# A change to a kernel

A Trainium2 kernel in raw Bass. Each change is traced through the code before it is run; then its result is given, and at the end why.

## The inputs

From the reference program:

~~~python
D_MODEL = 1024
BATCH = 1
SEQ = 256
DEPTH = 1
DEC_BATCH = 1
DEC_SEQ = 64
PAST_LEN = 512
CHUNK = 64
N_META = 16
Q_BLOCK = 128
M_HEADS = 4
M_DK = D_MODEL // M_HEADS
M_DV = D_MODEL // M_HEADS
M_QK = M_HEADS * M_DK
M_V = M_HEADS * M_DV
CONV_W = 4
A_HEADS = 8
NOPE_DIM = 128
ROPE_DIM = 64
V_HEAD = 128
Q_LORA = 3 * D_MODEL // 8
KV_LORA = D_MODEL // 4
ROPE_THETA = 10000.0
ATTN_SCALE = (NOPE_DIM + ROPE_DIM) ** -0.5
N_EXPERTS = 32
TOP_K = 4
D_FF = D_MODEL
SWIGLU_LIMIT = 7.0
SWIGLU_ALPHA = 1.702
MOE_BLOCK = 128
EPS = 1e-6
IN_SIZES = (2 * M_QK, M_V, M_V, M_HEADS, M_HEADS, Q_LORA, KV_LORA, ROPE_DIM, D_MODEL, D_MODEL)
IN_SPLITS = tuple(int(s) for s in np.cumsum(IN_SIZES)[:-1])
D_IN = int(sum(IN_SIZES))
kernel_name = 'hybrid_mlstm_mla_moe_stream_step'
~~~

The reference program's inputs, by name, type and shape:

~~~text
x_prompt: float32 [1, 256, 1024]
x_sample: float32 [1, 64, 1024]
cache_kv_latent: float32 [1, 1, 512, 256]
cache_k_rope: float32 [1, 1, 512, 64]
state_mlstm_C: float32 [1, 1, 4, 256, 256]
state_mlstm_n: float32 [1, 1, 4, 256]
state_mlstm_m: float32 [1, 1, 4]
state_conv: float32 [1, 1, 3, 2048]
meta_tokens: float32 [16, 1024]
g_mix_norm: float32 [1, 1024]
w_in: float32 [1, 1024, 6856]
b_if: float32 [1, 8]
w_conv: float32 [1, 4, 2048]
b_conv: float32 [1, 2048]
g_mh_norm: float32 [1, 1024]
w_proj_a: float32 [1, 1024, 1024]
g_q_norm: float32 [1, 384]
g_kv_norm: float32 [1, 256]
w_uq: float32 [1, 384, 1536]
w_uk: float32 [1, 256, 8, 128]
w_uv: float32 [1, 256, 8, 128]
w_proj_b: float32 [1, 1024, 1024]
w_out: float32 [1, 1024, 1024]
g_ffn_norm: float32 [1, 1024]
w_router: float32 [1, 1024, 32]
b_router: float32 [1, 32]
w_gate_up: float32 [1, 32, 1024, 2048]
b_gate_up: float32 [1, 32, 2048]
w_down: float32 [1, 32, 1024, 1024]
b_down: float32 [1, 32, 1024]
g_final_norm: float32 [1024]
~~~

## The kernel

This version passes the check below. Parts that the changes do not touch are left out, as marked.

~~~python
import concourse.bass as bass
import numpy as np
from concourse import mybir
from contextlib import ExitStack
F32 = mybir.dt.float32
I32 = mybir.dt.int32
U32 = mybir.dt.uint32
ALU = mybir.AluOpType
ACT = mybir.ActivationFunctionType
AX = mybir.AxisListType
D = 1024
KD = D // 128
TS, TM, TX = 64, 16, 256
TP = TM + TX
NT = TS + TP
# ... lines 16 to 18 left out
KEYS = [(64, 128), (192, 128), (320, 16), (0, 64)]
# ... lines 20 to 36 left out
def constants():
# ... lines 38 to 45 left out
    pos = np.concatenate([TM + PAST + np.arange(TS), np.arange(TP)]).astype(np.float32)
# ... lines 47 to 52 left out
    for c0, n in CHUNKS:
# ... lines 54 to 68 left out
                               np.where(p % BLK, 2 * NT, NT - 1)], axis=1))
    return c
PANELS = [("ifq", 0), ("kv", 1), ("uq0", 2), ("ukuv", 3), ("qk0", 0), ("qk1", 1), ("qk2", 0), ("uq1", 2), ("qk3", 1),
          ("v0", 0), ("v1", 1), ("g2", 2), ("o0", 0), ("o1", 1), ("pb0", 0), ("g3", 1), ("pb1", 2), ("g0", 0), ("pa0", 1),
          ("g1", 2), ("pa1", 0), ("wo0", 1), ("wo1", 2)]
SLOT = 4096
UPSLOT, DNSLOT = [4, 5, 3, 0], [1, 2]
def by_chunk(pair, h, src):
    return [(pair[:, TS * h:TS * h + TS], src[:, 0:TS]),
            (pair[:, 2 * TS + TM * h:2 * TS + TM * h + TM], src[:, TS:TS + TM]),
            (pair[:, 2 * (TS + TM):2 * NT].rearrange("p (c h t) -> p c h t", c=4, h=2)[:, :, h, :],
             src[:, TS + TM:NT].rearrange("p (c t) -> p c t", c=4))]
FILL_AT = {"q": 0, "ql": 1, 0: 2, 3: 3, 5: 4, 6: 5}
FILL_MLA = [("qk", n) for n in range(1, 16)] + [("v", n) for n in range(8)]
def mla_fill(hp, at):
    n = 6 * hp + FILL_AT[at] if at in FILL_AT else len(FILL_MLA)
    return FILL_MLA[n] if n < len(FILL_MLA) else None
def mlstm_fill(c, s):
    if c < 2:
        return ("o", 4 * c + s)
    n = 2 * (c - 2) + s // 2
    return ("yb", n) if s % 2 else ("g", 8 + n)
UPD = [0, 4, 1, 5, 2, 6, 3, 7]
def at_heads(g, m):
    return slice(64 * g, 64 * g + m)
def both_heads(m):
    return [slice(0, 128)] if m == 64 else [at_heads(0, m), at_heads(1, m)]
def job_list():
    j = [("vecT",), ("convT",)]
    j += [("xT", t, s) for t in range(3) for s in range(2)]
    j += [("cq", 0), ("igfr",), ("cq", 1), ("cq", 2)]
    j += [("ckv", 0), ("ckv", 1)] + [("cacheT", t) for t in range(4)] + [("ssq",), ("ssk",), ("krs",)]
    j += [("qk", 0)]
    for hp in range(4):
# ... lines 103 to 125 stand in the diff
        j += [("num", c, p) for p in range(2)]
        j += [mlstm_fill(c, 1)]
        j += [("upd", c, i) for i in UPD]
        j += [mlstm_fill(c, 2), mlstm_fill(c, 3)]
        if c in (0, 5):
            j += [("nT", c)]
        if c:
            j += [("hT", c - 1)]
    j += [("hT", 5), ("g", 0), ("g", 1)]
    for n in range(8):
        j += [("ya", n)] + ([("g", n + 2)] if n < 6 else [])
    for t in range(3):
        j += [("out", t, 0)] + [("x2T", t - 1, s) for s in range(2) if t] + [("out", t, 1)]
        j += [("lg", t - 1)] if t else []
    j += [("pos",), ("cntT",), ("x2T", 2, 0), ("x2T", 2, 1), ("lg", 2), ("pend",), ("tab",), ("be",), ("gT",)]
    return j
JOBS = job_list()
JOB = {name: n for n, name in enumerate(JOBS)}
assert len(JOB) == len(JOBS)
def qcol(col):
    return col if col < TS else col + 3
def build(nc, i, o, x_rows_dram, y_rows_dram):
    with ExitStack() as ctx:
        def sb(name, shape, dt=F32):
            return ctx.enter_context(nc.sbuf_tensor(name, shape, dt))
        def sem(name):
            return ctx.enter_context(nc.semaphore(name))
        ring = sb("ring", [128, 6 * SLOT])
        r_xt = sb("r_xt", [128, KD * NT])
        r_o = sb("r_o", [128, KD * NT])
        r_kv = sb("r_kv", [128, 3968])
        r_qk = sb("r_qk", [128, 16 * (NT + 3)])
        r_v = sb("r_v", [128, KD * NT])
        r_c = sb("r_c", [128, 4112])
# ... lines 160 to 196 left out
        kvrow = r3(r_kv[:, 2016:3296], 4)
# ... lines 198 to 299 left out
        def bank(name):
            return banks[JOB[name] % 8]
        def filled(eng, *name):
            n = JOB[name]
            eng.wait_ge(bank_full[n % 8], n // 8 + 1)
        def taken(eng, *name):
            n = JOB[name]
            eng.wait_ge(bank_free[n % 8], n // 8 + 1)
# ... lines 308 to 310 left out
        ld_cache, ld_x1, ld_C, stored_kv = sem("ld_cache"), sem("ld_x1"), sem("ld_C"), sem("stored_kv")
# ... lines 312 to 314 left out
        (rms_v, rms_s, xn_ready, cq_ready, kv_ready, kr_ready, low_v, low_s, conv_done, sig_ready, qk_ready,
         tail_done, pad_set, ones_set, n_set, lg_d, lg_a, gates_x, gates4, wprev_ready, e_ready, q_scaled, hs_v, hs_s,
         hn_ready, q_ready, pmax, pnorm, mix_a, x1_ss, x1_v, x1_s, x2_ready, chosen_set, gate_x, gate_e, moe_tab,
         stored, stored_c) = map(sem, (
             "rms_v", "rms_s", "xn_ready", "cq_ready", "kv_ready", "kr_ready", "low_v", "low_s", "conv_done",
# ... lines 320 to 351 left out
        for name, p in PANELS:
# ... lines 353 to 356 left out
            elif name[:2] in sq_w:
# ... lines 358 to 360 left out
            elif name[:2] == "uq":
# ... lines 362 to 378 left out
        def _(sp):
# ... lines 380 to 484 left out
            for r in range(4):
# ... lines 486 to 489 left out
                for t, (c0, m) in enumerate(ROWS):
                    sp.dma_start(y_turn(t, r), y_rows_dram[8 * c0:8 * c0 + 8 * m, :].rearrange("(t h) d -> t (h d)", h=8)[
                        :, 1024 * r:1024 * r + 1024]).then_inc(fin_y[3 * r + t], 16)
            for t in range(3):
# ... lines 494 to 497 left out
                elif t == 1:
# ... lines 499 to 503 left out
        def _(pe):
# ... lines 505 to 511 left out
            def group(out, pairs, **kw):
                for n, (l, r) in enumerate(pairs):
# ... lines 514 to 523 left out
            for t, (c0, n) in enumerate(ROWS):
# ... lines 525 to 533 left out
            for t in range(3):
                for s in range(2):
                    taken(pe, "xT", t, s)
            panel_here(pe, "ifq")
            project(("cq", 0), "ifq", 8, 128)
            panel_here(pe, "kv")
            pe.wait_ge(w_if_set, 3)
            b = begin("igfr")
            for k in range(KD):
                for row, w in ((0, w_if[:, k, :]), (64, PV["kv"][:, k, 256:320])):
                    ins = pe.matmul(b[row:row + 64, 0:NT], w, xT[:, k, :], start=(k == 0), stop=(k == KD - 1),
                                    skip_group_check=True)
            end(ins, "igfr")
            for n in range(1, 3):
                project(("cq", n), "ifq", 8 + 128 * n, 128)
            for n in range(2):
                project(("ckv", n), "kv", 128 * n, 128)
            pe.wait_ge(ld_cache, 32)
            for t in range(4):
                b = begin("cacheT", t)
                turn(b[:, 0:128], cache_row[:, t, 0:128])
                turn(b[:, 128:256], cache_row[:, t, 128:256])
                end(turn(b[0:64, 256:384], cache_row[:, t, 256:320]), "cacheT", t)
            pe.wait_ge(ld_const, 16)
            for name, lo, hi in (("ssq", 0, 3), ("ssk", 3, 5)):
                pe.wait_ge(cq_ready, hi)
                b = begin(name)
                end(group(b[:, 0:NT], [(cst("ones"), sq[:, k, :]) for k in range(lo, hi)]), name)
            pe.wait_ge(kr_in, 1)
            b = begin("krs")
            end(group(b[0:64, 0:NT], [(cst("swap", 64), kr_raw)]), "krs")
            def fill(name):
                if name is None:
                    return
                kind, n = name
                panel = {"qk": f"qk{n // 4}", "v": f"v{n // 4}", "o": f"o{n // 4}", "g": f"g{n // 4}",
                         "ya": f"pa{n // 4}", "yb": f"pb{n // 4}"}[kind]
                panel_here(pe, panel)
# ... lines 572 to 579 stand in the diff
                    turn(b[0:m, 128:256], lat[:, 1, c0:c0 + m])
                    end(turn(b[0:m, 256:320], krT[:, c0:c0 + m]), "kvrow", t)
                pe.wait_ge(gates4, 1)
                b = begin("cols")
                for c, (c0, m) in enumerate(CHUNKS):
                    for q, row in enumerate((R_A, R_DN, R_WK)):
                        at = 12 * c + 4 * q
                        ins = turn(b[0:m, at:at + 4], row[:, c0:c0 + m])
                end(ins, "cols")
            def values_out(hp):
                for c in range(6):
                    taken(pe, "ol", hp, c)
                for h in (0, 1):
                    b = begin("ov", hp, h)
                    at = 128 * (2 * hp + h)
                    end(group(b[:, 0:NT], [(PV["uv"][:, r, at:at + 128], olat[:, r, h, :]) for r in (0, 1)]),
                        "ov", hp, h)
            panel_here(pe, "ukuv")
            for hp in range(4):
                b = begin("ukT", hp)
                for h in (0, 1):
                    for r in (0, 1):
                        at = 128 * (2 * hp + h)
                        ins = turn(b[:, 256 * h + 128 * r:256 * h + 128 * r + 128], PV["uk"][:, r, at:at + 128])
                end(ins, "ukT", hp)
                w = f"uq{hp // 2}"
                panel_here(pe, w)
                for h in (0, 1):
# ... lines 608 to 615 stand in the diff
                    b = begin("qrs", hp, h)
                    end(group(b[0:64, 0:NT], [(cst("swap", 64), qx[:, h, :])]), "qrs", hp, h)
                taken(pe, "ukT", hp)
                for h in (0, 1):
                    taken(pe, "qn", hp, h)
                for n in range(4):
                    h, r = n // 2, n % 2
                    b = begin("ql", hp, n)
                    end(group(b[:, 0:NT], [(ukT[:, h, 128 * r:128 * r + 128], qn[:, h, :])]), "ql", hp, n)
                fill(mla_fill(hp, "ql"))
                for n in range(4):
                    taken(pe, "ql", hp, n)
                pe.wait_ge(q_ready, 2 * hp + 2)
# ... lines 629 to 635 stand in the diff
                    qr_ = qr[:, 2 * c0:2 * c0 + 2 * m]
                    parts = [(cache_lat, 0, PAST, cache_kr), (lat, 0, TS, krT)] if c == 0 else \
                        [(lat, TS, c0 + m - TS, krT)]
                    for p, (kl, k0, n, kr_) in enumerate(parts):
                        b = begin("sc", hp, c, p)
                        end(group(b[0:2 * m, 0:n], [(ql_[r], kl[:, r, k0:k0 + n]) for r in (0, 1)]
                                  + [(qr_, kr_[:, k0:k0 + n])]), "sc", hp, c, p)
                def key_tiles(c):
                    if c == 0:
                        return [(0, k, 128, cache_row[:, k, :]) for k in range(4)] + [(1, 4, TS, kvrow[:, 3, :])]
                    n = sum(CHUNKS[c]) - TS
                    return [(0, k, min(128, n - 128 * k), kvrow[:, k, :]) for k in range((n + 127) // 128)]
                def turn_probs(hp, c):
                    u, m, sizes = 6 * hp + c, CHUNKS[c][1], key_tiles(c)
                    pr = prob[0:2 * m, u % 2, :]
                    pe.wait_ge(pnorm, u + 1)
                    for p in range(sizes[-1][0] + 1):
                        b = begin("pT", hp, c, p)
                        for pp, k, n, _ in sizes:
                            if pp == p:
                                ins = turn(b[0:n, 128 * (k % 4):128 * (k % 4) + 2 * m], pr[:, 128 * k:128 * k + n])
                        end(ins, "pT", hp, c, p)
                def attend(hp, c):
                    u, m, sizes = 6 * hp + c, CHUNKS[c][1], key_tiles(c)
                    pt = pT[:, u % 2, :, :]
                    for p in range(sizes[-1][0] + 1):
                        taken(pe, "pT", hp, c, p)
                    b = begin("ol", hp, c)
                    for r in (0, 1):
                        ins = group(b[:, 128 * r:128 * r + 2 * m],
                                    [(row[0:n, 128 * r:128 * r + 128], pt[0:n, k, 0:2 * m]) for _, k, n, row in sizes])
                    end(ins, "ol", hp, c)
                for c in range(8):
                    if c < 6:
# ... lines 670 to 684 stand in the diff
                    h = p + 2 * g
                    ins = pe.matmul(b[64 * g:64 * g + 64, 0:NT], cst("sel", 4)[:, 128 * h:128 * h + 64], R_MX, start=True,
                                    stop=True, skip_group_check=True)
                end(ins, "mx", p)
            pe.wait_ge(tail_done, 16)
            b = begin("convrow")
            end(turn(b[0:96, 0:128], tail[:, :, :, :].rearrange("p a b c -> p (a b c)")), "convrow")
            for n in range(8):
                taken(pe, "v", n)
            pe.wait_ge(qk_ready, 16)
            for hp in range(4):
                for h in (0, 1):
                    taken(pe, "ov", hp, h)
            def heads_turned(c):
                m = CHUNKS[c][1]
                pe.wait_ge(hn_ready, c + 1)
                b = begin("hT", c)
                for k in range(4):
                    src = num[:, c % 2, k // 2, 128 * (k % 2):128 * (k % 2) + 128]
                    ins = turn(b[:, 128 * k:128 * k + 128], src)
                end(ins, "hT", c)
            for c, (c0, m) in enumerate(CHUNKS):
                q0 = qcol(c0)
                for s in range(2):
                    b = begin("krow", c, s)
                    for k in range(4):
                        ins = turn(b[0:m, 128 * k:128 * k + 128], qk[:, 8 + 4 * s + k, q0:q0 + m])
                    end(ins, "krow", c, s)
                for s in range(2):
                    b = begin("vrow", c, s)
                    for k in range(4):
                        ins = turn(b[0:m, 128 * k:128 * k + 128], vT[:, 4 * s + k, c0:c0 + m])
                    end(ins, "vrow", c, s)
                b = begin("s", c)
# ... lines 719 to 728 left out
                taken(pe, "s", c)
                for s in range(2):
                    taken(pe, "krow", c, s)
                    taken(pe, "vrow", c, s)
# ... lines 733 to 736 left out
                else:
                    for n in range(8):
                        taken(pe, "upd", c - 1, n)
# ... lines 740 to 759 left out
                if c in (0, 5):
                    for n in range(8):
                        taken(pe, "upd", c, n)
# ... lines 763 to 769 left out
            for c in range(6):
                taken(pe, "hT", c)
# ... lines 772 to 789 left out
            def router(t):
                c0, m = ROWS[t]
                for s in range(2):
                    taken(pe, "x2T", t, s)
# ... lines 794 to 831 left out
            pairs = [(inslot[0:m, 4 * t + k, :], spread[0:m, 4 * t + k, :]) for t, (_, m) in enumerate(ROWS)
                     for k in range(4)]
            b = begin("tab")
            for n, (l, r) in enumerate(pairs):
# ... lines 836 to 844 left out
            for t, (c0, m) in enumerate(ROWS):
                ins = turn(b[0:NE, c0:c0 + m], gmat[0:m, t, :])
            end(ins, "gT")
            taken(pe, "gT")
# ... lines 849 to 857 left out
            for name in ("pos", "cntT", "pend", "be", "tab", "gT"):
                taken(pe, name)
# ... lines 860 to 942 left out
        def _(act):
# ... lines 944 to 948 left out
            def take(ins, *name):
                n = JOB[name]
                ins.then_inc(bank_free[n % 8], 1)
                act.wait_ge(bank_free[n % 8], n // 8 + 1)
# ... lines 953 to 955 left out
            def copy(out, src, scale=1.0):
                return act.activation(out, src, ACT.Copy, scale=scale)
# ... lines 958 to 966 left out
            for t, (_, n) in enumerate(ROWS):
# ... lines 968 to 970 left out
            for t, (_, n) in enumerate(ROWS):
# ... lines 972 to 974 left out
            take(copy(vec[:, 0:NVEC], bank(("vecT",))[:, 0:NVEC]), "vecT")
            filled(act, "convT")
            take(copy(convst[:, :, :], bank(("convT",))[:, 0:48].rearrange("p (j c) -> p j c", j=3)), "convT")
            filled(act, "igfr")
            signal(copy(kr_raw, bank(("igfr",))[64:128, 0:NT]), kr_in, 1)
# ... lines 980 to 983 left out
            for n in range(3):
                filled(act, "cq", n)
                signal(act.activation(sq[:, n, :], bank(("cq", n))[:, 0:NT], ACT.Square), cq_ready, n + 1)
                take(copy(cq[:, n, :], bank(("cq", n))[:, 0:NT], vec[:, V_GQ + n:V_GQ + n + 1]), "cq", n)
# ... lines 988 to 991 left out
            for n in range(2):
                filled(act, "ckv", n)
                signal(act.activation(sq[:, 3 + n, :], bank(("ckv", n))[:, 0:NT], ACT.Square), cq_ready, n + 4)
                take(copy(lat[:, n, :], bank(("ckv", n))[:, 0:NT]), "ckv", n)
            for t in range(4):
                filled(act, "cacheT", t)
                p = bank(("cacheT", t))
                step(copy(cache_lat[:, :, 128 * t:128 * t + 128], p[:, 0:256].rearrange("p (r t) -> p r t", r=2)))
                take(copy(cache_kr[:, 128 * t:128 * t + 128], p[0:64, 256:384]), "cacheT", t)
            act.wait_ge(low_v, 2)
            for n, r in enumerate((rk, rq)):
# ... lines 1003 to 1008 left out
            act.wait_ge(pad_set, 1)
            def fill(name):
                if name is None:
                    return
                kind, n = name
                p = bank(name)
                if kind == "qk":
                    if n:
                        sigmoid_qk(n - 1)
                    filled(act, *name)
                    if n >= 2:
                        act.wait_ge(tail_done, n - 1)
                    step(copy(u_pad[:, n % 2, 0:3], convst[:, :, n]))
                    step(copy(u_pad[:, n % 2, 3:67], p[:, 0:64]))
                    take(copy(u_pad[:, n % 2, 70:342], p[:, 64:NT]), *name)
                elif kind == "v":
                    if n == 0:
                        sigmoid_qk(15)
                    filled(act, *name)
                    take(copy(vT[:, n, :], p[:, 0:NT]), *name)
                elif kind == "o":
                    filled(act, *name)
                    take(act.activation(oT[:, n, :], p[:, 0:NT], ACT.Sigmoid), *name)
                elif kind == "g":
                    m = n - 8 if n >= 8 else n + 8
                    if m >= 2:
                        act.wait_ge(mix_a, m - 1)
                    filled(act, *name)
                    take(act.activation(sig[:, n % 2, 0:NT], p[:, 0:NT], ACT.Sigmoid), *name)
            fill(("qk", 0))
            def values_out(hp):
                for h in (0, 1):
                    filled(act, "ov", hp, h)
                    take(copy(ovT[:, 2 * hp + h, :], bank(("ov", hp, h))[:, 0:NT]), "ov", hp, h)
# ... lines 1043 to 1052 stand in the diff
                    for j, (dst, src) in enumerate(by_chunk(qlat[:, n % 2, :], n // 2, bank(("ql", hp, n))[:, 0:NT])):
                        if j < 2:
                            step(copy(dst, src))
                        else:
                            take(copy(dst, src), "ql", hp, n)
                fill(mla_fill(hp, "ql"))
                for c in range(7):
                    if c < 6:
                        u, m = 6 * hp + c, CHUNKS[c][1]
                        act.wait_ge(pmax, u + 1)
                        if u >= 2:
                            filled(act, "pT", (u - 2) // 6, (u - 2) % 6, 1 if (u - 2) % 6 == 0 else 0)
                        parts = [(0, PAST), (PAST, TS)] if c == 0 else [(0, CHUNKS[c][0] + m - TS)]
                        for p, (at, n) in enumerate(parts):
                            take(act.activation(prob[0:2 * m, u % 2, at:at + n], bank(("sc", hp, c, p))[0:2 * m, 0:n],
                                                ACT.Exp, bias=st[0:2 * m, u % 2, 3:4], scale=SCALE,
# ... lines 1069 to 1074 stand in the diff
                        if u >= 2:
                            filled(act, "ol", (u - 2) // 6, (u - 2) % 6)
                        filled(act, "pT", hp, c - 1, 0)
                        p = bank(("pT", hp, c - 1, 0))[:, :].rearrange("p (k q) -> p k q", k=4)
                        if c == 1:
                            take(copy(pT[:, u % 2, 0:4, :], p), "pT", hp, 0, 0)
                            filled(act, "pT", hp, 0, 1)
                            take(copy(pT[0:64, u % 2, 4, :], bank(("pT", hp, 0, 1))[0:64, 0:128]), "pT", hp, 0, 1)
                        else:
                            f, rest = n // 128, n % 128
                            if f:
# ... lines 1086 to 1097 stand in the diff
                taken(act, "mx", p)
            taken(act, "cols")
            for c, (c0, m) in enumerate(CHUNKS):
                if c:
                    taken(act, "s", c - 1)
                for p in range(2):
                    for rows in both_heads(m):
                        ins = act.activation(wexp[rows, p, 0:m], emat[rows, p, c0:c0 + m], ACT.Exp,
                                             bias=colT[rows, c, 0, p:p + 1])
                        if rows.stop > 64:
                            signal(ins, e_ready, 2 * c + p + 1)
                        else:
                            step(ins)
                if c >= 2:
                    filled(act, "upd", c - 2, 7)
                for s in range(2):
                    filled(act, "krow", c, s)
                    p = bank(("krow", c, s))
                    h, rows = 2 * s, at_heads(s, m)
                    step(copy(krow[rows, c % 2, 0:256], p[0:m, 0:256], colT[0:m, c, 2, h:h + 1]))
                    take(copy(krow[rows, c % 2, 256:512], p[0:m, 256:512], colT[0:m, c, 2, h + 1:h + 2]), "krow", c, s)
                for s in range(2):
                    filled(act, "vrow", c, s)
                    v = vrow[at_heads(s, m), c % 2, :].rearrange("p (h e) -> p h e", h=2)[:, :, 0:256]
                    take(copy(v, bank(("vrow", c, s))[0:m, :].rearrange("p (h e) -> p h e", h=2)), "vrow", c, s)
                fill(mlstm_fill(c, 0))
                if c == 1:
                    act.wait_ge(num_clear, 1)
                if c >= 2:
                    filled(act, "hT", c - 2)
                for p in range(2):
                    filled(act, "num", c, p)
                    b = bank(("num", c, p))
                    for rows in both_heads(m):
                        step(act.activation(junk[rows, 0:256], b[rows, 0:256], ACT.Square, accum_out=hs[rows, 0, p:p + 1]))
                        ins = copy(num[rows, c % 2, p, :], b[rows, 0:257])
# ... lines 1134 to 1147 left out
                if c in (0, 5):
                    filled(act, "nT", c)
                    take(copy(nrow[:, c // 5, :], bank(("nT", c))[0:8, 0:128]), "nT", c)
            for n in range(8):
                fill(("g", n))
            def norm_x1(t):
                n = ROWS[t][1]
                taken(act, "out", t, 0)
                taken(act, "out", t, 1)
# ... lines 1157 to 1160 left out
            def x2_turned(t):
                c0, m = ROWS[t]
                for s in range(2):
                    filled(act, "x2T", t, s)
                    take(copy(x2T[:, 4 * s:4 * s + 4, c0:c0 + m],
# ... lines 1166 to 1169 left out
            for t, (_, n) in enumerate(ROWS):
# ... lines 1171 to 1174 left out
            take(copy(gateT, bank(("gT",))[0:NE, 0:NT]), "gT")
            act.wait_ge(moe_tab, 1)
            nb = act.value_load(nbi[0:1, 0:1].bitcast(I32), min_val=NE, max_val=MAXB)
            def tokens():
                return copy(xg[:, :, :], banks[0][:, :].rearrange("p (k s) -> p k s", k=8))
            act.wait_ge(m_gath, 1)
            signal(tokens(), m_xg, 1)
            with act.Fori(0, nb) as b:
# ... lines 1183 to 1187 left out
                copy(hidT[:, :, :], banks[1][:, :].rearrange("p (j s) -> p j s", j=4)).then_inc(m_hidT, 1)
                act.wait_ge(m_down, 4 * b + 4)
                copy(yrow, banks[4][:, :]).then_inc(m_yrow, 1)
# ... lines 1191 to 1210 left out
        def _(dve):
# ... lines 1212 to 1216 left out
            def take(ins, *name):
                n = JOB[name]
                ins.then_inc(bank_free[n % 8], 1)
                dve.wait_ge(bank_free[n % 8], n // 8 + 1)
# ... lines 1221 to 1229 left out
            for t, (_, n) in enumerate(ROWS):
                dve.wait_ge(rms_s, t + 1)
                signal(ts(ss[0:n, t:t + 1], ss[0:n, t:t + 1], 1.0 / D, ALU.mult, EPS, ALU.add), rms_v, t + 1)
            for t, (_, n) in enumerate(ROWS):
# ... lines 1234 to 1236 left out
            taken(dve, "vecT")
            for t, (c0, m) in enumerate(ROWS):
# ... lines 1239 to 1262 left out
            for c, (c0, m) in enumerate(CHUNKS):
# ... lines 1264 to 1270 left out
            for n, (name, r, w) in enumerate((("ssq", rq, QL), ("ssk", rk, KVL))):
# ... lines 1272 to 1278 left out
            signal(tt(krT, krT, kr_tmp, ALU.add), kr_ready, 1)
            dve.wait_ge(low_s, 1)
            step(dve.reciprocal(rk, rk))
            for n in range(2):
                signal(stt(lat[:, n, :], lat[:, n, :], vec[:, V_GKV + n:V_GKV + n + 1], rk, ALU.mult, ALU.mult),
                       kv_ready, n + 1)
            dve.wait_ge(low_s, 2)
            step(dve.reciprocal(rq, rq))
            def cols_out():
                filled(dve, "cols")
                p = bank(("cols",))
                def cols(c, g):
                    m, at, heads = CHUNKS[c][1], 12 * c, slice(0, 4) if g == 0 else slice(2, 4)
                    dst = colT[at_heads(g, m), c, :, 0:heads.stop - heads.start]
                    return dve.tensor_copy(dst, p[0:m, at:at + 12].rearrange("p (a b) -> p a b", a=3)[:, :, heads])
                for c in range(6):
                    step(cols(c, 0))
                    if c < 5:
                        step(cols(c, 1))
                take(cols(5, 1), "cols")
            def conv_silu(n):
                taken(dve, "qk", n)
                u = u_pad[:, n % 2, :]
                def w(j):
                    return vec[:, V_WCONV + 16 * j + n:V_WCONV + 16 * j + n + 1]
                step(ts(qk[:, n, :], u[:, 0:339], w(0), ALU.mult, vec[:, V_BCONV + n:V_BCONV + n + 1], ALU.add))
                for j in (1, 2):
                    step(stt(qk[:, n, :], u[:, j:j + 339], w(j), qk[:, n, :], ALU.mult, ALU.add))
                signal(stt(qk[:, n, :], u[:, 3:342], w(3), qk[:, n, :], ALU.mult, ALU.add), conv_done, n + 1)
                dve.wait_ge(sig_ready, n + 1)
                signal(stt(qk[:, n, :], qk[:, n, :], 1.0 if n < 8 else 1.0 / 16, sig[:, n % 2, :],
                           ALU.mult, ALU.mult), qk_ready, n + 1)
            def fill(name):
                if name is None:
                    return
                kind, n = name
                if kind == "qk":
                    conv_silu(n - 1)
                elif kind == "v" and n == 0:
                    conv_silu(15)
                elif kind == "o":
                    taken(dve, "o", n)
                    step(ts(oT[:, n, :], oT[:, n, :], vec[:, V_GMH + n:V_GMH + n + 1], ALU.mult))
                elif kind == "yb":
                    taken(dve, "g", 8 + n)
                    filled(dve, "yb", n)
                    ins = tt(mixed[:, n, :], bank(("yb", n))[:, 0:NT], sig[:, n % 2, 0:NT], ALU.mult)
                    take(ins, "yb", n)
                    dve.sem_inc(mix_a, 1)
                elif kind == "ya":
                    taken(dve, "g", n)
                    filled(dve, "ya", n)
                    take(tt(sig[:, n % 2, 0:NT], bank(("ya", n))[:, 0:NT], sig[:, n % 2, 0:NT], ALU.mult), "ya", n)
                    signal(tt(mixed[:, n, :], mixed[:, n, :], sig[:, n % 2, 0:NT], ALU.add), mix_a, 9 + n)
            for hp in range(4):
                for h in (0, 1):
                    filled(dve, "qn", hp, h)
# ... lines 1336 to 1343 stand in the diff
                    take(tt(qtmp, bank(("qrs", hp, h))[0:64, 0:NT], cst("sin", 64), ALU.mult), "qrs", hp, h)
                    step(tt(qx[:, h, :], qx[:, h, :], cst("cos", 64), ALU.mult))
                    for j, ((dst, a), (_, b)) in enumerate(zip(by_chunk(qr, h, qx[:, h, :]), by_chunk(qr, h, qtmp))):
                        ins = tt(dst, a, b, ALU.add)
                        if j < 2:
                            step(ins)
                        else:
                            signal(ins, q_ready, 2 * hp + h + 1)
                fill(mla_fill(hp, "ql"))
                for c in range(8):
                    if c < 6:
                        u, m = 6 * hp + c, CHUNKS[c][1]
                        s = st[0:2 * m, u % 2, :]
                        parts = [PAST, TS] if c == 0 else [CHUNKS[c][0] + m - TS]
                        for p, n in enumerate(parts):
                            filled(dve, "sc", hp, c, p)
                            step(dve.tensor_reduce(s[:, p:p + 1], bank(("sc", hp, c, p))[0:2 * m, 0:n], AX.X, ALU.max))
                        if c == 0:
                            step(tt(s[:, 0:1], s[:, 0:1], s[:, 1:2], ALU.max))
                        signal(ts(s[:, 3:4], s[:, 0:1], -SCALE, ALU.mult), pmax, u + 1)
                    if 1 <= c <= 6:
                        u, (c0, m) = 6 * hp + c - 1, CHUNKS[c - 1]
                        n = PAST + TS if c == 1 else c0 + m - TS
                        s = st[0:2 * m, u % 2, :]
                        for p in range(2 if c == 1 else 1):
                            taken(dve, "sc", hp, c - 1, p)
                        if c == 1:
                            step(tt(s[:, 4:5], s[:, 4:5], s[:, 5:6], ALU.add))
# ... lines 1372 to 1377 stand in the diff
                        p = bank(("ol", hp, c - 2))[:, 0:256].rearrange("p (r q) -> p r q", r=2)[:, :, 0:2 * m]
                        for r in (0, 1):
                            ins = dve.tensor_copy(olat[:, r, :, c0:c0 + m],
                                                  p[:, r, :].rearrange("p (h t) -> p h t", h=2))
                            if r:
                                take(ins, "ol", hp, c - 2)
                            else:
                                step(ins)
                    fill(mla_fill(hp, c))
            signal(dve.tensor_copy(C[:, :, 256], vec[:, V_N0:V_N0 + 8]), n_set, 1)
            for p in range(2):
                filled(dve, "mx", p)
                take(stt(emat[:, p, :], bank(("mx", p))[:, 0:NT], -1.0, cst("mask"), ALU.mult, ALU.add),
                     "mx", p)
            def heads_out(c):
                c0, m = CHUNKS[c]
                filled(dve, "hT", c)
                p = bank(("hT", c))[:, :].rearrange("p (k g t) -> p k g t", k=4, g=2)
                for g in range(2):
                    o_ = oT[:, 4 * g:4 * g + 4, c0:c0 + m]
                    ins = tt(o_, p[:, :, g, 0:m], o_, ALU.mult)
                    if g == 0:
                        step(ins)
                    else:
                        take(ins, "hT", c)
            dve.wait_ge(wprev_ready, 4)
            for c, (c0, m) in enumerate(CHUNKS):
                q0 = qcol(c0)
                if c:
                    filled(dve, "num", c - 1, 1)
                dve.wait_ge(e_ready, 2 * c + 2)
                filled(dve, "s", c)
                for rows in both_heads(m):
                    ins = tt(sT[rows, :, 0:m], bank(("s", c))[rows, 0:128].rearrange("p (h l) -> p h l", h=2)[:, :, 0:m],
                             wexp[rows, :, 0:m], ALU.mult)
# ... lines 1413 to 1423 left out
                if c == 2:
                    dve.wait_ge(stored_kv, 16 * 8)
                fill(mlstm_fill(c, 0))
                for p in range(2):
                    taken(dve, "num", c, p)
# ... lines 1429 to 1595 left out
                ins = stt(x1[0:m, t, :], y_turn(t, r), gate_by[0:m, t, r:r + 1], x1[0:m, t, :], ALU.mult, ALU.add)
                if r < 3:
                    step(ins)
                else:
                    signal(ins, fin_sum, t + 1)
            def fin_mean(t):
                m = ROWS[t][1]
                r = ss[0:m, 12 + t:13 + t]
                dve.wait_ge(fin_ss, t + 1)
                signal(ts(r, r, 1.0 / D, ALU.mult, EPS, ALU.add), fin_v, t + 1)
            def fin_scale(t):
                m = ROWS[t][1]
                r = ss[0:m, 12 + t:13 + t]
                dve.wait_ge(fin_s, t + 1)
                step(dve.reciprocal(r, r))
                signal(stt(x1[0:m, t, :], x1[0:m, t, :], r, g_fin_b[0:m, :], ALU.mult, ALU.mult), fin_out, t + 1)
            for r in range(3):
                for t in range(3):
                    add_turn(t, r)
            add_turn(0, 3)
            add_turn(1, 3)
            fin_mean(0)
            add_turn(2, 3)
            fin_scale(0)
            fin_mean(1)
            fin_scale(1)
            fin_mean(2)
            fin_scale(2)
        @block.gpsimd
        def _(pool):
            pool.memset(u_pad[:, :, 67:70], 0.0).then_inc(pad_set, 1)
            pool.memset(w_if, 0.0).then_inc(w_if_set, 1)
            panel_here(pool, "ifq")
            pool.wait_ge(w_if_set, 1)
            pool.tensor_copy(w_if[:, :, 0:4], PV["ifq"][:, :, 0:4]).then_inc(w_if_set, 1)
            pool.tensor_copy(w_if[:, :, 32:36], PV["ifq"][:, :, 4:8]).then_inc(w_if_set, 1)
            def store(dst, src, s=stored):
                pool.dma_start(dst, src).then_inc(s, 16)
            for t, (c0, m) in enumerate(KEYS):
                taken(pool, "kvrow", t)
                if t < 3:
                    store(o["p_lat"][0, 0, c0 - TS:c0 - TS + m, :], kvrow[0:m, t, 0:256], stored_kv)
                    store(o["p_kr"][0, 0, c0 - TS:c0 - TS + m, :], kvrow[0:m, t, 256:320], stored_kv)
                else:
                    store(o["s_lat"][0, 0], kvrow[0:m, t, 0:256], stored_kv)
                    store(o["s_kr"][0, 0], kvrow[0:m, t, 256:320], stored_kv)
            for n in range(16):
                taken(pool, "qk", n)
                pool.tensor_copy(tail[:, 0, :, n], u_pad[:, n % 2, 64:67])
                pool.tensor_copy(tail[:, 1, :, n], u_pad[:, n % 2, 339:342]).then_inc(tail_done, 1)
            filled(pool, "ov", 3, 1)
            ones = vrow.rearrange("p c (h e) -> p c h e", h=2)[:, :, :, 256]
            pool.memset(ones, 1.0).then_inc(ones_set, 1)
            pool.memset(num[:, 1, :, :], 0.0).then_inc(num_clear, 1)
            taken(pool, "convrow")
            for w, name in enumerate(("s_conv", "p_conv")):
                store(o[name][0, 0].rearrange("j (c p) -> (j c) p", p=128), tailrow[48 * w:48 * w + 48, :])
            pool.wait_ge(gates_x, 1)
            for w, name in enumerate(("s_m", "p_m")):
                pool.dma_start(o[name][0].rearrange("b h -> h b"), mst[:, 8 - 2 * w:9 - 2 * w],
                               allow_slow_non_contiguous=True).then_inc(stored, 16)
            for c, w in ((0, "s"), (5, "p")):
                for n in range(8):
                    taken(pool, "upd", c, n)
                store(o[w + "_C"][0, 0].rearrange("h (b p) e -> p (h b) e", p=128), C[:, :, 0:256], stored_c)
                taken(pool, "nT", c)
                store(o[w + "_n"][0, 0].rearrange("h (b p) -> (h b) p", p=128), nrow[:, c // 5, :])
            for t, (c0, m) in enumerate(ROWS):
                pool.wait_ge(x2_ready, t + 1)
                pool.dma_start(x_rows_dram[c0:c0 + m, :], x2[0:m, t, :]).then_inc(x_sent, 16)
            def rows_in(column):
                pool.indirect_dma_start(xrow, None, x_rows_dram[:, :],
                                        bass.IndirectOffsetOnAxis(ap=column[0:BLK, :].bitcast(U32), axis=0),
                                        bounds_check=NT - 1, oob_is_err=False).then_inc(m_xrow, 16)
            pool.wait_ge(x_sent, 48)
            pool.wait_ge(idx_set, 1)
            rows_in(idx[:, 0, 0:1])
            pool.wait_ge(moe_tab, 1)
            nb = pool.value_load(nbi[0:1, 0:1].bitcast(I32), min_val=NE, max_val=MAXB)
            pool.sem_inc(yrow_free, 1)
            pool.wait_ge(idx_set, 2)
            pool.wait_ge(m_gath, 1)
            rows_in(idx[:, 0, 1:2])
            with pool.Fori(0, nb) as b:
                pool.wait_ge(m_gath, b + 2)
                pool.wait_ge(m_xrow, 16 * b + 32)
                pool.sem_inc(pool_goes, 1)
# ... lines 1683 to 1701 left out
            pool.wait_ge(stored_kv, 16 * 8)
# ... lines 1703 to 1707 left out
OUTS = [("y_p", (1, TX, D)), ("y_s", (1, TS, D)), ("p_lat", (1, 1, TP, KVL)), ("p_kr", (1, 1, TP, ROPE)),
        ("p_C", (1, 1, 4, 256, 256)), ("p_n", (1, 1, 4, 256)), ("p_m", (1, 1, 4)), ("p_conv", (1, 1, 3, 2048)),
        ("s_lat", (1, 1, TS, KVL)), ("s_kr", (1, 1, TS, ROPE)), ("s_C", (1, 1, 4, 256, 256)), ("s_n", (1, 1, 4, 256)),
# ... lines 1711 to 1728 left out
~~~

## The check

Each version is built for the chip and then run in the instruction-level simulator with its race detector on. The run must end, and the outputs must be finite and agree with the reference within bounds. A version can fail by a data race, a semaphore race, a deadlock, NaN or inf, wrong values, a read of memory that it has not written, or a refusal by the build. The simulator fills memory that was never written with NaN and refuses most reads of bytes that still belong to an earlier tile. The race detector takes semaphore waits and drains, with what follows from them, as order. Queue order serves between TensorE's matmuls and transposes, except in the row-tile case below; on another engine it does not order a compute instruction's write after an earlier compute instruction's read, whatever the distance. It also counts as data races, when nothing orders them, two engines on one PSUM bank and 32-partition quadrant, reads included; two matmuls from different row tiles of one tiling mode into one bank and quadrant; and two Pool instructions in which different Q7 cores both read or both write the same 16 partitions, the cores being counted from each operand's start partition. A wait on an engine's compute instruction covers its earlier compute instructions. Most reads of SBUF or PSUM bytes last written under another tensor's name are refused, padding included.

## Change 1, to the kernel above

~~~diff
--- before.py
+++ after.py
@@ -103,23 +103,20 @@
         j += [("ukT", hp)]
         for h in (0, 1):
             j += [("qn", hp, h), ("qr", hp, h)]
-        if hp == 0:
-            j += [("kvrow", t) for t in range(4)] + [("cols",)]
         j += [mla_fill(hp, "q")] + [("qrs", hp, h) for h in (0, 1)] + [("ql", hp, i) for i in range(4)]
         j += [mla_fill(hp, "ql")]
         for n in range(8):
             if n < 6:
                 j += [("sc", hp, n, p) for p in range(2 if n == 0 else 1)]
-            if n == 1 and hp:
-                j += [("ov", hp - 1, h) for h in (0, 1)]
+            if n == 1:
+                j += [("ov", hp - 1, h) for h in (0, 1)] if hp else [("kvrow", t) for t in range(4)] + [("cols",)]
             if n >= 2:
                 j += [("ol", hp, n - 2)]
             if 1 <= n <= 6:
                 j += [("pT", hp, n - 1, p) for p in range(2 if n == 1 else 1)]
             if mla_fill(hp, n):
                 j += [mla_fill(hp, n)]
-    j += [("ov", 3, h) for h in (0, 1)]
-    j += [("wi", h) for h in range(4)] + [("mx", p) for p in range(2)] + [("convrow",)]
+    j += [("wi", h) for h in range(4)] + [("ov", 3, h) for h in (0, 1)] + [("mx", p) for p in range(2)] + [("convrow",)]
     for c in range(6):
         j += [("krow", c, s) for s in range(2)] + [("vrow", c, s) for s in range(2)] + [("s", c)]
         j += [mlstm_fill(c, 0)]
@@ -572,8 +569,6 @@
                 project(name, panel, 128 * (n % 4), 128, {"ya": oT, "yb": ovT}.get(kind, xT))
             fill(("qk", 0))
             def keys_turned():
-                pe.wait_ge(kv_ready, 2)
-                pe.wait_ge(kr_ready, 1)
                 for t, (c0, m) in enumerate(KEYS):
                     b = begin("kvrow", t)
                     turn(b[0:m, 0:128], lat[:, 0, c0:c0 + m])
@@ -608,8 +603,6 @@
                     at = 192 * (2 * (hp % 2) + h)
                     project(("qn", hp, h), w, at, 128, cq, 3)
                     project(("qr", hp, h), w, at + 128, 64, cq, 3)
-                if hp == 0:
-                    keys_turned()
                 fill(mla_fill(hp, "q"))
                 for h in (0, 1):
                     taken(pe, "qr", hp, h)
@@ -629,7 +622,8 @@
                 if hp == 0:
                     for t in range(4):
                         taken(pe, "cacheT", t)
-                        taken(pe, "kvrow", t)
+                    pe.wait_ge(kv_ready, 2)
+                    pe.wait_ge(kr_ready, 1)
                 def scores(hp, c):
                     c0, m = CHUNKS[c]
                     ql_ = [qlat[:, r, 2 * c0:2 * c0 + 2 * m] for r in (0, 1)]
@@ -670,15 +664,20 @@
                         scores(hp, c)
                     if c == 1 and hp:
                         values_out(hp - 1)
+                    elif c == 1:
+                        keys_turned()
+                    if c == 2 and hp == 0:
+                        for t in range(4):
+                            taken(pe, "kvrow", t)
                     if c >= 2:
                         attend(hp, c - 2)
                     if 1 <= c <= 6:
                         turn_probs(hp, c - 1)
                     fill(mla_fill(hp, c))
-            values_out(3)
             for h in range(4):
                 b = begin("wi", h)
                 end(group(b[:, 0:NT], [(cst("sel", 4)[:, 128 * h:128 * h + 128], R_WI)]), "wi", h)
+            values_out(3)
             for p in range(2):
                 b = begin("mx", p)
                 for g in range(2):
@@ -1043,10 +1042,6 @@
             for hp in range(4):
                 filled(act, "ukT", hp)
                 take(copy(ukT[:, :, :], bank(("ukT", hp))[:, :].rearrange("p (h r) -> p h r", h=2)), "ukT", hp)
-                if hp == 0:
-                    for t, (c0, m) in enumerate(KEYS):
-                        filled(act, "kvrow", t)
-                        take(copy(kvrow[0:m, t, :], bank(("kvrow", t))[0:m, 0:320]), "kvrow", t)
                 fill(mla_fill(hp, "q"))
                 for n in range(4):
                     filled(act, "ql", hp, n)
@@ -1069,6 +1064,10 @@
                                                 accum_out=st[0:2 * m, u % 2, 4 + p:5 + p]), "sc", hp, c, p)
                     if c == 1 and hp:
                         values_out(hp - 1)
+                    elif c == 1:
+                        for t, (c0, m) in enumerate(KEYS):
+                            filled(act, "kvrow", t)
+                            take(copy(kvrow[0:m, t, :], bank(("kvrow", t))[0:m, 0:320]), "kvrow", t)
                     if c:
                         u, (c0, m) = 6 * hp + c - 1, CHUNKS[c - 1]
                         n = c0 + m - TS
@@ -1086,12 +1085,12 @@
                                 step(copy(pT[:, u % 2, 0:f, 0:2 * m], p[:, 0:f, 0:2 * m]))
                             take(copy(pT[0:rest, u % 2, f, 0:2 * m], p[0:rest, f, 0:2 * m]), "pT", hp, c - 1, 0)
                     fill(mla_fill(hp, c))
-            values_out(3)
             for h in range(4):
                 filled(act, "wi", h)
                 take(copy(wib[:, h, :], bank(("wi", h))[:, 0:NT]), "wi", h)
                 step(copy(wprev[:, h, 0:1], wib[:, h, 63:64]))
                 signal(copy(wprev[:, h, 1:6], wib[:, h, 79:NT:64]), wprev_ready, h + 1)
+            values_out(3)
             filled(act, "convrow")
             take(copy(tailrow[:, :], bank(("convrow",))[0:96, 0:128]), "convrow")
             for p in range(2):
@@ -1336,8 +1335,6 @@
                     take(tt(qn[:, h, :], bank(("qn", hp, h))[:, 0:NT], rq, ALU.mult), "qn", hp, h)
                     filled(dve, "qr", hp, h)
                     take(tt(qx[:, h, :], bank(("qr", hp, h))[0:64, 0:NT], rq[0:64, :], ALU.mult), "qr", hp, h)
-                if hp == 0:
-                    cols_out()
                 fill(mla_fill(hp, "q"))
                 for h in (0, 1):
                     filled(dve, "qrs", hp, h)
@@ -1372,6 +1369,8 @@
                         step(dve.reciprocal(s[:, 6:7], s[:, 4:5]))
                         signal(ts(prob[0:2 * m, u % 2, 0:n], prob[0:2 * m, u % 2, 0:n], s[:, 6:7], ALU.mult),
                                pnorm, u + 1)
+                    if c == 1 and hp == 0:
+                        cols_out()
                     if c >= 2:
                         c0, m = CHUNKS[c - 2]
                         filled(dve, "ol", hp, c - 2)
~~~

### Trace

1. The hunks in order.
 - `job_list`, first hunk: `kvrow` 0-3 and `cols` move from before `("qk",1)` to after `("sc",0,1,0)`, which renumbers banks (`JOB % 8`). `ov 3` moves behind `wi`.
 - PE `keys_turned`: loses the `kv_ready` and `kr_ready` waits.
 - PE, `hp == 0`: the early call of `keys_turned` goes.
 - PE before `scores`: `taken(pe, "kvrow", t)` becomes `kv_ready`/`kr_ready` waits.
 - PE chunk loop: `keys_turned()` at c = 1, `taken kvrow` at c = 2. `values_out(3)` goes behind `wi`.
 - ACT, three hunks: the `kvrow` copies leave the place after `ukT` and go to c = 1 behind the `Exp`. `values_out(3)` goes behind `wi`.
 - DVE, two hunks: `cols_out()` moves to c = 1 behind `pnorm`.
 - Pool: no hunk.

2. New job numbers by hand. `vecT` 0, `convT` 1, `xT` 2-7, `cq 0` 8, `igfr` 9, `cq 1`, `cq 2` 10-11, `ckv` 12-13, `cacheT` 14-17, `ssq` 18, `ssk` 19, `krs` 20, `qk 0` 21, `ukT 0` 22, `qn`/`qr` 23-26. `mla_fill(0,"q")` gives `FILL_MLA[0]` = `qk 1`, job 27. `qrs` 28-29, `ql` 30-33. `mla_fill(0,"ql")` gives `FILL_MLA[1]` = `qk 2`, job 34. `sc 0,0` is 35-36, `mla_fill(0,0)` = `qk 3` is 37, `sc 0,1` is 38, `kvrow` 39-42, `cols` 43, `pT 0,0` 44-45, `sc 0,2` 46, `ol 0,0` 47.

3. Does PE issue in list order? At c = 1 it runs `scores(0,1)` (38), `keys_turned` (39-43), `turn_probs(0,0)` (44-45); at c = 2, 46 and then 47. At the tail it runs `wi`, `ov 3`, `mx`, which is the list's order too. The numbering agrees.

4. Do `lat` and `krT` still have their waits? `scores` reads `lat` from c = 0 (`parts` holds `(lat, 0, TS, krT)`). The new lines `pe.wait_ge(kv_ready, 2)` and `pe.wait_ge(kr_ready, 1)` stand ahead of it, and `keys_turned` runs later on the same queue. Covered.

5. Is `kvrow` written before `attend` reads it? `attend(0,0)` at c = 2 follows `taken(pe, "kvrow", t)` for all four tiles. Covered on PE.

6. Who else depends on the `kvrow` jobs? The Pool stream does, and no hunk touches it. Its order is: `for t, (c0, m) in enumerate(KEYS): taken(pool, "kvrow", t)` with the stores, and only afterwards `for n in range(16): taken(pool, "qk", n)` with the two `tail` copies, the second ending in `.then_inc(tail_done, 1)`. So the first `tail_done` comes after all four `kvrow` jobs have been taken.

7. Who waits on `tail_done`? ACT's `fill` for `qk` does: `if n >= 2: act.wait_ge(tail_done, n - 1)`, because `u_pad` has two slots. For `qk 2` that is `tail_done >= 1`. In the printed code only Pool's loop increments it, and PE's `wait_ge(tail_done, 16)` matches exactly its sixteen trips.

8. Where does ACT meet `qk 2`, compared with its `kvrow` copies? For hp = 0 the new ACT order is: `ukT`; `fill(("qk",1))`, where n = 1 gives no tail wait; the `ql` copies; `fill(mla_fill(0,"ql"))` = `qk 2`; then the chunk loop, c = 0 and c = 1. The `kvrow` takes now sit at c = 1. Before the change they stood ahead of `fill(mla_fill(hp, "q"))`, thus ahead of `qk 2`, and Pool could run on to `tail` 0.

9. Question: can Pool's `kvrow` wait pass by some other increment? `kvrow 0` is job 39, bank 7, and the wait is `bank_free[7] >= 39 // 8 + 1` = 5. Bank 7's jobs so far are 7, 15, 23, 31 and 39, so the fifth increment has to be the take of job 39 itself. That take is ACT's `take(copy(kvrow...))` at c = 1. No other increment can satisfy it.

10. Followed to the end:
 - ACT at `qk 2` first runs `sigmoid_qk(1)` and passes `filled`, since PE has projected job 34. It then stops at `tail_done >= 1`, with the count at 0.
 - Pool stands at `bank_free[7] >= 5`. Job 39's take stands behind ACT's stopped instruction in the same stream.
 - PE goes on. `sc 0,0` (35-36) reuse the banks of 27 and 28, which are free. `qk 3` (37) needs 29, `sc 0,1` (38) needs 30, and 39-41 need 31-33, all taken. `kvrow 3` (42) needs job 34, `qk 2`, freed; ACT never frees it, so PE stops.
 - DVE sets `pmax` 1, then `conv_silu(2)` waits `taken(dve, "qk", 2)` and stops.
 All four streams are blocked, and ACT and Pool wait on each other directly.

11. Could ACT reach a later instruction past the wait? The Trainium skill states that ScalarE's queue is strict FIFO, and `act.wait_ge(tail_done, ...)` stands ahead of the copies in that stream. The cycle therefore does not depend on timing.

12. The remaining places. DVE's `cols_out` at c = 1 comes after `pnorm` 1, and PE's `cols` does not need `pnorm`, so no cycle arises between those two. `cols` (43) reuses the bank of job 35, freed by ACT's first `Exp`; that is reachable only without the stall. The setter of `gates4` is left out and is not guessed at.

13. At the tail, `values_out(3)` behind `wi` agrees on PE and ACT. Pool's `filled(pool, "ov", 3, 1)` only waits for something produced later. The `wi` copies wait on nothing from `ov`. No cycle arises there.

14. Weighing. Order, banks and the `lat`/`krT` waits hold. What decides it is the Pool stream, left unchanged: `tail_done` 1 lies behind `kvrow`, `kvrow` now lies behind `qk 2` on ACT, and `qk 2` needs `tail_done` 1. This is met in the first head pair on every schedule, before any output is formed. The forecast is a deadlock.

Verdict before the run: it deadlocks (chance of passing: 3 in 100).

### Result

The version deadlocked.

~~~text
DeadlockException: Deadlock detected!
simulate(): machine quiescent with 18 timeline(s) still parked — deadlock:
  core 0 I-2894: parked on SemWait { wait: SyncWait { sync_type: semaphore, id: 156, ant_name: Some("tail_done"), wait_mode: sem_ge_imm, wait_value: Some(1), wait_reg: None }, receive_overhead_ns: 8 }
  core 0 I-4135: parked on SemWait { wait: SyncWait { sync_type: semaphore, id: 110, ant_name: Some("bank_free2"), wait_mode: sem_ge_imm, wait_value: Some(5), wait_reg: None }, receive_overhead_ns: 7 }
  core 0 I-5665: parked on SemWait { wait: SyncWait { sync_type: semaphore, id: 115, ant_name: Some("bank_free7"), wait_mode: sem_ge_imm, wait_value: Some(5), wait_reg: None }, receive_overhead_ns: 8 }
  core 0 I-590: parked on SemWait { wait: SyncWait { sync_type: semaphore, id: 110, ant_name: Some("bank_free2"), wait_mode: sem_ge_imm, wait_value: Some(5), wait_reg: None }, receive_overhead_ns: 29 }
[cut]
~~~

## Trying a fix

Step 10 found this fault. The wait on `tail_done` for 1 is ACT's at `qk 2`; the wait on `bank_free7` for 5 is Pool's for `kvrow 0`, job 39. `bank_free2` for 5 fits PE before job 42 and DVE before `conv_silu(2)`, both needing job 34 freed. The message is cut there. Pool must serve the tails first.

~~~diff
--- before.py
+++ after.py
@@ -1631,4 +1631,8 @@
             def store(dst, src, s=stored):
                 pool.dma_start(dst, src).then_inc(s, 16)
+            for n in range(16):
+                taken(pool, "qk", n)
+                pool.tensor_copy(tail[:, 0, :, n], u_pad[:, n % 2, 64:67])
+                pool.tensor_copy(tail[:, 1, :, n], u_pad[:, n % 2, 339:342]).then_inc(tail_done, 1)
             for t, (c0, m) in enumerate(KEYS):
                 taken(pool, "kvrow", t)
@@ -1639,8 +1643,4 @@
                     store(o["s_lat"][0, 0], kvrow[0:m, t, 0:256], stored_kv)
                     store(o["s_kr"][0, 0], kvrow[0:m, t, 256:320], stored_kv)
-            for n in range(16):
-                taken(pool, "qk", n)
-                pool.tensor_copy(tail[:, 0, :, n], u_pad[:, n % 2, 64:67])
-                pool.tensor_copy(tail[:, 1, :, n], u_pad[:, n % 2, 339:342]).then_inc(tail_done, 1)
             filled(pool, "ov", 3, 1)
             ones = vrow.rearrange("p c (h e) -> p c h e", h=2)[:, :, :, 256]
~~~

Each tail copy now waits only for its own `qk` job, so ACT passes `qk 2` and `qk 3` and reaches the `kvrow` copies. The stores start after `qk 15`, still ahead of DVE's `stored_kv` wait for 128 in the later chunk loop. Late `bank_free` increments follow the counted ones through bank reuse. The main risk is hidden: ACT now writes `wib` before `ov 3`, and the placement of `wib` is left out, so it may share bytes with live data. Chance of passing: 74 in 100.

The patched version passed the check.

The pass confirms that `tail_done` no longer waits behind `kvrow`, and the risk named for `wib`, a guess at left-out lines, did not show. The patch cures the cycle and keeps every move of the change. It gives up the early start of the eight stores, which now follow all sixteen tail trips although two suffice to let ACT reach the `kvrow` copies. The patched version was not run on a chip.

## Why change 1 failed

The rule is in the code: a semaphore wait holds its stream, with every increment that stands behind it. The same Pool order was safe in the earlier passing kernel, because ACT took `kvrow` ahead of `fill(mla_fill(hp, "q"))` and so before its first `tail_done` wait. The Trainium skill names unsatisfiable waits as a cause of hangs, so a chip would hang too (not run).

The trace in hindsight. The forecast was right. Steps 6, 8 and 10 decided it, and they hold.

Step 12 left the setter of `gates4` open, since its lines are left out. The patched version keeps the same PE, ACT and DVE moves and passes, so neither that wait nor the reorder of `wi` and `ov 3` in step 13 blocks it. No second fault showed.

To carry over. When a producing job moves later in one engine's stream, list every other engine that waits for it, those the diff leaves untouched included, and check what each posts only after that wait. If the producing engine needs one of those posts, directly or through another engine's stream, before it reaches the moved job, the streams deadlock.
